# A change to a kernel

A Trainium2 kernel in Tile for eight cores. Each change is traced through the code before it is run; then its result is given, and at the end why.

## The inputs

From the reference program:

~~~python
D_MODEL = 4096
BATCH = 1
SEQ = 256
DEPTH = 1
HEAD_DIM = 128
N_HEADS = D_MODEL // HEAD_DIM
N_HEADS_A = N_HEADS // 2
N_HEADS_B = N_HEADS - N_HEADS_A
D_A = N_HEADS_A * HEAD_DIM
D_B = N_HEADS_B * HEAD_DIM
D_MIX = D_A + D_B
DILATED_PATTERNS = ((128, 1), (512, 4), (2048, 16))
Q_BLOCK = 128
NSA_KV_HEADS = 2
NSA_GROUP = N_HEADS_B // NSA_KV_HEADS
D_KV_B = NSA_KV_HEADS * HEAD_DIM
CMP_BLOCK = 32
CMP_STRIDE = 16
CMP_HIDDEN = 2 * HEAD_DIM
SLC_BLOCK = 64
SLC_TOP = 16
SLC_LOCAL = 2
WIN_B = 512
NORM_EPS = 1e-6
kernel_name = 'hybrid_dilated_nsa_block'
_drawn_inputs = setup_float32
def setup_float32(seed: int = 0) -> dict:
    key = jax.random.key(0)
    ks = jax.random.split(key, 14)
    d_in = sum(_in_widths())
    f = CMP_BLOCK * HEAD_DIM
    nrm = jax.random.normal
    return {
        'x': nrm(ks[0], (BATCH, SEQ, D_MODEL), jnp.float32),
        'norm_g': 1.0 + 0.02 * nrm(ks[1], (DEPTH, D_MODEL), jnp.float32),
        'w_in': nrm(ks[2], (DEPTH, D_MODEL, d_in), jnp.float32) * D_MODEL ** -0.5,
        'cmp_k_pe': 0.1 * nrm(ks[3], (DEPTH, CMP_BLOCK, HEAD_DIM), jnp.float32),
        'cmp_k_w1': nrm(ks[4], (DEPTH, f, CMP_HIDDEN), jnp.float32) * f ** -0.5,
        'cmp_k_w2': nrm(ks[5], (DEPTH, CMP_HIDDEN, HEAD_DIM), jnp.float32) * CMP_HIDDEN ** -0.5,
        'cmp_v_pe': 0.1 * nrm(ks[6], (DEPTH, CMP_BLOCK, HEAD_DIM), jnp.float32),
        'cmp_v_w1': nrm(ks[7], (DEPTH, f, CMP_HIDDEN), jnp.float32) * f ** -0.5,
        'cmp_v_w2': nrm(ks[8], (DEPTH, CMP_HIDDEN, HEAD_DIM), jnp.float32) * CMP_HIDDEN ** -0.5,
        'out_g_a': 1.0 + 0.02 * nrm(ks[9], (DEPTH, D_A), jnp.float32),
        'out_g_b': 1.0 + 0.02 * nrm(ks[10], (DEPTH, D_B), jnp.float32),
        'w_out': nrm(ks[11], (DEPTH, D_MIX, D_MODEL), jnp.float32) * D_MIX ** -0.5,
        'final_g': 1.0 + 0.02 * nrm(ks[12], (D_MODEL,), jnp.float32),
    }
def setup_float32(seed=0):
    import zlib
    import numpy as np
    out = dict(_drawn_inputs(seed))
    spreads = {}
    factors = {'norm_g': 3.205,
     'cmp_k_pe': 8.0,
     'out_g_a': 30.867,
     'out_g_b': 32.096,
     'final_g': 8.297,
     'cmp_v_pe': 5.465}
    for name, (base, spread) in spreads.items():
        noise = np.random.default_rng([zlib.crc32(name.encode()), seed]).standard_normal(out[name].shape)
        drawn = base * np.exp(spread * noise) if base else spread * noise
        out[name] = jnp.asarray(drawn.astype(out[name].dtype))
    for name, factor in factors.items():
        out[name] = (out[name] * factor).astype(out[name].dtype)
    return out
def setup_inputs():
    return {k: jnp.asarray(v).astype(jnp.bfloat16) for k, v in setup_float32(0).items()}
~~~

## The kernel

This version passes the check below.

~~~python
import math
import numpy as np
import concourse.bass as bass
from concourse import mybir
from concourse.libnrt import PhysicalAddress, get_dma_mask_from_physical, logical_to_physical_core_id
F32 = mybir.dt.float32
BF16 = mybir.dt.bfloat16
ALU = mybir.AluOpType
ACT = mybir.ActivationFunctionType
AX = mybir.AxisListType
ET = mybir.EngineType
NEG = -1.0e30
EPS = 1e-6
QA, KA, VA, ZA, QB, KV, ZB, GB = 0, 2048, 4096, 6144, 8192, 10240, 11776, 13824
CORES = ("core_a", "core_b", "hbm")
def input_shard_spec():
    return {
        "x": (None, None, CORES),
        "norm_g": (None, CORES),
        "cmp_k_pe": (None, CORES, None),
        "cmp_k_w1": (None, CORES, None),
        "cmp_v_pe": (None, CORES, None),
        "cmp_v_w1": (None, CORES, None),
        "out_g_a": (None, CORES),
        "out_g_b": (None, CORES),
        "w_out": (None, None, CORES),
        "final_g": (CORES,),
    }
def _slopes():
    sl = (2.0 ** (-8.0 * np.arange(1, 17) / 16)).astype(np.float32).reshape(8, 1, 2)
    return np.ascontiguousarray(np.broadcast_to(sl, (8, 128, 2)))
def kernel(tc, ins, outs):
    nc = tc.nc
    x, w_in, w_out, out = ins["x"], ins["w_in"], ins["w_out"], outs[0]
    sl_np = _slopes()
    sl_d = nc.inline_tensor(sl_np, name="slope_const")
    pe_, dve, act, pool, sp = nc.tensor, nc.vector, nc.scalar, nc.gpsimd, nc.sync
    groups = [list(range(8))]
    with (
        tc.sbuf_pool(name="sb", bufs=1) as sb,
        tc.sbuf_pool(name="wp", bufs=33) as wp,
        tc.sbuf_pool(name="tmp", bufs=3) as tp,
        tc.psum_pool(name="ps", bufs=8) as pp,
        tc.manual_schedule(),
    ):
        def bank(dt=F32):
            t = pp.tile([128, 512 if dt == F32 else 1024], dt, name="bank", tag="bank")
            return t
        xn = sb.tile([128, 2, 512], BF16, name="xn")
        ng = sb.tile([128, 4], BF16, name="ng")
        x_s = [sb.tile([128, 130 if p == 3 else 128], F32, name=f"x_s{p}") for p in range(4)]
        x_all = [sb.tile([128, 8, 130 if p == 3 else 128], F32, name=f"x_all{p}") for p in range(4)]
        idf = sb.tile([128, 128], F32, name="idf")
        idb = sb.tile([128, 128], BF16, name="idb")
        onesb = sb.tile([128, 128], BF16, name="onesb")
        rows = sb.tile([128, 128], BF16, name="rows")
        hg = sb.tile([128, 4, 128], BF16, name="hg")
        pc = sb.tile([128, 4, 128], BF16, name="pc")
        cols = sb.tile([128, 12], F32, name="cols")
        mA = sb.tile([128, 384], F32, name="mA")
        mC = sb.tile([128, 2, 15], F32, name="mC")
        cend = sb.tile([128, 2, 15], F32, name="cend")
        rvis = sb.tile([128, 2], F32, name="rvis")
        slp = sb.tile([128, 2], F32, name="slp")
        jrow = sb.tile([128, 384], F32, name="jrow")
        mB = sb.tile([128, 384], F32, name="mB")
        biasA = sb.tile([128, 2, 384], F32, name="biasA")
        biasB = sb.tile([128, 2, 384], F32, name="biasB")
        biasC = sb.tile([128, 2, 30], F32, name="biasC")
        warm = sb.tile([128, 512], BF16, name="warm")
        rr = sb.tile([128, 2], F32, name="rr")
        mhalf = sb.tile([128, 2], F32, name="mhalf")
        R = sb.tile([128, 256], F32, name="R")
        gates = sb.tile([128, 2, 6], F32, name="gates")
        w1 = sb.tile([128, 2, 4, 256], BF16, name="w1")
        w2 = sb.tile([128, 2, 2, 128], BF16, name="w2")
        gfr = sb.tile([128, 512], BF16, name="gfr")
        gfin = sb.tile([128, 512], BF16, name="gfin")
        gin = sb.tile([128, 4, 48], BF16, name="gin")
        g_s = sb.tile([128, 8, 12], F32, name="g_s")
        g_all = sb.tile([128, 8, 12], F32, name="g_all")
        kv_s = sb.tile([128, 2, 192], BF16, name="kv_s")
        kv_all = sb.tile([128, 2, 1536], BF16, name="kv_all")
        kvg = sb.tile([128, 2, 4, 128], BF16, name="kvg")
        kwT = sb.tile([128, 2, 256], BF16, name="kwT")
        cT = sb.tile([128, 2, 2, 272], BF16, name="cT")
        rl = sb.tile([128, 2, 4, 30], BF16, name="rl")
        h_s = sb.tile([128, 120], F32, name="h_s")
        h_all = sb.tile([128, 8, 120], F32, name="h_all")
        kcmpT = sb.tile([128, 15], BF16, name="kcmpT")
        vcmp = sb.tile([128, 128], BF16, name="vcmp")
        qbT = sb.tile([128, 2, 256], BF16, name="qbT")
        qaT = sb.tile([128, 2, 256], BF16, name="qaT")
        kaT = sb.tile([128, 2, 256], BF16, name="kaT")
        va = sb.tile([128, 2, 256], BF16, name="va")
        I32 = mybir.dt.int32
        cntA, dist, dmod = biasA[:, 1, :], biasA[:, 0, :].bitcast(I32), biasB[:].bitcast(I32)
        oT = sb.tile([128, 2, 256], F32, name="oT")
        hitA = oT[:].rearrange("p a c -> p (a c)")[:, 0:384]
        y_s = [sb.tile([128, 130], F32, name=f"y_s{i}") for i in range(4)]
        y_all = [sb.tile([128, 8, 130], F32, name=f"y_all{i}") for i in range(4)]
        rab = sb.tile([128, 2, 2], F32, name="rab")
        tmpo = sb.tile([128, 2, 512], F32, name="tmpo")
        ss_s = [sb.tile([128, 2 + i], F32, name=f"ss_s{i}") for i in range(2)]
        ss_all = [sb.tile([128, 8, 2 + i], F32, name=f"ss_all{i}") for i in range(2)]
        u_all = [sb.tile([128, 8, 128], F32, name=f"u_all{i}") for i in range(4)]
        shared = [t[:] for t in x_all] + [kv_all[:], h_all[:], g_all[:]] + [t[:] for t in y_all] + [t[:] for t in u_all] + [t[:] for t in ss_all]
        with tc.collective(replica_groups=groups, shared_outs=shared, sems=15) as cc:
            dve.memset(warm[:], 0.0)
            dve.memset(rows[:], 0.0)
            pool.memset(idf[:], 1.0)
            pool.affine_select(out=idf[:], in_=idf[:], pattern=[[-1, 128]], compare_op=ALU.is_equal,
                               fill=0.0, base=0, channel_multiplier=1)
            pool.tensor_copy(idb[:], idf[:])
            def after(inst, first, reason):
                tc.add_manual_dep(
                    inst.ins, first.ins.name,
                    mybir.DependencyInfo(mybir.DependencyClass.Sync, mybir.DependencyReason.DATA),
                    reason=reason)
            last = []
            DEPTH = 4
            def dma(out_ap, in_ap, paced=True):
                d = sp.dma_start(out=out_ap, in_=in_ap)
                if paced:
                    if len(last) >= DEPTH:
                        after(d, last[-DEPTH], "pace")
                    last.append(d)
                return d
            def kslice(t, i):
                return t.rearrange("(r q p) c -> q p r c", q=4, p=128)[i // 2, :, 4 * (i % 2):4 * (i % 2) + 4, :]
            def wtile():
                return wp.tile([128, 4, 262], BF16, name="wc", tag="wc")
            def wload(c0, i):
                t = wtile()
                dma(t[:, :, 0:256], kslice(w_in[0, :, bass.ds(c0, 256)], i))
                return t
            apid = act.partition_id()
            sp.dma_start(out=xn[:, :, 0:128], in_=x[0, :, 0:128].rearrange("(t p) c -> p t c", p=128))
            sp.dma_start(out=ng[:], in_=ins["norm_g"][0, :].rearrange("(k p) -> p k", p=128))
            sp.dma_start(out=xn[:, :, 128:512], in_=x[0, :, 128:512].rearrange("(t p) c -> p t c", p=128))
            pid = sp.partition_id()
            vpid = dve.partition_id()
            first = {ET.SP: sp.snap((8 - pid) >> 3)}
            vhalf = nc.s_assert_within(vpid >> 2, 0, 1, skip_runtime_bounds_check_because="core index is below 8")
            p512 = sp.snap(pid * 512)
            p256 = sp.snap(pid * 256)
            p192 = sp.snap(pid * 192 + (KV - 64))
            wA = [[wtile()], [], [], []]
            last.append(act.dma_start(out=wA[0][0][:, :, 0:256],
                                      in_=kslice(w_in[0, :, bass.ds(act.snap(apid * 256 + VA), 256)], 0)))
            qb0 = wtile()
            act.dma_start(out=qb0[:, 0:2, 0:256],
                          in_=kslice(w_in[0, :, bass.ds(act.snap(apid * 256 + QB), 256)], 0)[:, 0:2, :])
            row_loads = [(rows[0:2, :], ins["out_g_a"][0, :].rearrange("(k p) -> k p", p=128)),
                         (rows[2:4, :], ins["out_g_b"][0, :].rearrange("(k p) -> k p", p=128)),
                         (rows[4:8, :], ins["cmp_k_pe"][0, :, :]), (rows[8:12, :], ins["cmp_v_pe"][0, :, :])]
            wbank = bank()
            def warmup(n):
                for _ in range(n):
                    pe_.matmul(wbank[:], warm[:, 0:128], warm[:], start=True, stop=True)
            warmup(4)
            def xpiece(p):
                if p == 0:
                    txs = [bank(BF16), bank(BF16)]
                    for tt in range(2):
                        pe_.transpose(txs[tt][:, 0:128], xn[:, tt, 0:128], idb[:])
                    for tt in range(2):
                        ev = dve.tensor_tensor(out=x_s[0][:, tt * 64:(tt + 1) * 64].bitcast(BF16), in0=txs[tt][:, 0:128],
                                               in1=ng[:, 0:1].to_broadcast([128, 128]), op=ALU.mult)
                    return ev
                tx = bank(BF16)
                for tt in range(2):
                    pe_.transpose(tx[:, tt * 128:(tt + 1) * 128], xn[:, tt, p * 128:(p + 1) * 128], idb[:])
                return dve.tensor_tensor(out=x_s[p][:, 0:128].bitcast(BF16), in0=tx[:, 0:256],
                                         in1=ng[:, p:p + 1].to_broadcast([128, 256]), op=ALU.mult)
            ev0 = xpiece(0)
            warmup(1)
            for p in range(1, 4):
                xpiece(p)
            warmup(3)
            for tt in range(2):
                junk = tp.tile([128, 512], BF16, name="junk", tag="junk")
                act.activation(out=junk[:], in_=xn[:, tt, :], func=ACT.Square,
                               accum_out=x_s[3][:, 128 + tt:129 + tt])
            due = {}
            def bcast(i, dst, src, pat, dep=None, more=False, kind="repeat"):
                inc = cc.remote_dma_broadcast_einops(dst, src, remote_sem=cc.sems[i], **{kind: pat})
                if dep is not None:
                    after(cc.last_trigger, dep, "order on the DMA engines")
                due.setdefault(i, []).append((inc, dst))
                if not more:
                    cc.wait_inc(cc.sems[i], sum(n for n, _ in due[i]), acquire=[d for _, d in due[i]])
            for i in range(8):
                for a, c0 in enumerate((p256 + VA, p256 + QB, p256 + KA, p256 + QA)):
                    if i or a > 0:
                        if i == 0 and a == 1:
                            dma(qb0[:, 2:4, 0:256], kslice(w_in[0, :, bass.ds(c0, 256)], 0)[:, 2:4, :])
                            after(last[-1], ev0, "after the first piece")
                            wA[a].append(qb0)
                        elif i == 0:
                            t = wtile()
                            src = kslice(w_in[0, :, bass.ds(c0, 256)], 0)
                            dma(t[:, 0:2, 0:256], src[:, 0:2, :], False)
                            dma(t[:, 2:4, 0:256], src[:, 2:4, :])
                            wA[a].append(t)
                        else:
                            wA[a].append(wload(c0, i))
                        if i == 4 and a == 1:
                            dma(slp[:], sl_d[bass.ds(pid, 1), :, :].rearrange("o p c -> p (o c)"), False)
                        if i in (2, 3, 4, 5) and a == 3:
                            dma(*row_loads[i - 2], False)
                        if i == 3 and a == 2:
                            dma(gin[:], w_in[0, bass.ds(p512, 512), GB:GB + 48].rearrange("(q p) c -> p q c", p=128), False)
            def consts_0():
                pool.memset(onesb[:], 1.0)
                pool.memset(mhalf[:], -0.5)
                pool.memset(hg[:], 0.0)
                pool.memset(gfr[:], 0.0)
                pool.memset(pc[:], 0.0)
                pool.iota(jrow[:, 0:128], pattern=[[1, 128]], base=0, channel_multiplier=0,
                          allow_small_or_imprecise_dtypes=True)
                pool.iota(jrow[:, 128:384], pattern=[[1, 256]], base=0, channel_multiplier=0,
                          allow_small_or_imprecise_dtypes=True)
                pool.memset(mB[:], 0.0)
                pool.affine_select(out=mB[:, 0:128], in_=mB[:, 0:128], pattern=[[-1, 128]],
                                   compare_op=ALU.is_ge, fill=NEG, base=0, channel_multiplier=1)
                pool.affine_select(out=mB[:, 128:384], in_=mB[:, 128:384], pattern=[[-1, 256]],
                                   compare_op=ALU.is_ge, fill=NEG, base=128, channel_multiplier=1)
                pool.iota(dist[:, 0:128], pattern=[[-1, 128]], base=1024, channel_multiplier=1)
                pool.iota(dist[:, 128:384], pattern=[[-1, 256]], base=1024 + 128, channel_multiplier=1)
                pool.iota(cend[:], pattern=[[0, 2], [16, 15]], base=31, channel_multiplier=0,
                          allow_small_or_imprecise_dtypes=True)
                pool.memset(mC[:], 0.0)
                pool.affine_select(out=mC[:], in_=mC[:], pattern=[[128, 2], [-16, 15]], compare_op=ALU.is_ge, fill=NEG,
                                   base=-31, channel_multiplier=1)
                pool.memset(rvis[:], 1.0)
                pool.affine_select(out=rvis[:], in_=rvis[:], pattern=[[128, 2]], compare_op=ALU.is_ge, fill=0.0,
                                   base=-31, channel_multiplier=1)
            def xcast(p):
                bcast(p, x_all[p][:], x_s[p][:], "R p c -> S p R c", last_x[(0, 5, 12, 19)[p]] if p else None, more=(p == 3))
            last_x = list(last)
            xcast(0)
            consts_0()
            seqs = {"kv": [], "zb": [], "za": []}
            for i in range(8):
                seqs["kv"].append(wload(p192, i))
            dma(w2[:, 0], ins["cmp_k_w2"][0].rearrange("(p i) c -> p i c", i=2), False)
            dma(w1[:, 0], ins["cmp_k_w1"][0].rearrange("(i p) c -> p i c", p=128))
            dma(w1[:, 1], ins["cmp_v_w1"][0].rearrange("(i p) c -> p i c", p=128))
            for nm, off in (("za", ZA), ("zb", ZB)):
                for i in range(8):
                    seqs[nm].append(wload(p256 + off, i))
                    if nm == "za" and i == 3:
                        dma(w2[:, 1], ins["cmp_v_w2"][0].rearrange("(p i) c -> p i c", i=2), False)
            wo = []
            korder = [(br, h, r) for br in range(2) for h in range(2) for r in range(8)]
            for n in range(16):
                br, h, r = korder[2 * n]
                t = wtile()
                src = w_out[0, br * 2048:(br + 1) * 2048, :].rearrange("(r h p) c -> h p r c", h=2, p=128)
                dma(t[:].rearrange("p a b -> p (a b)")[:, 0:1024].rearrange("p (a b) -> p a b", a=2),
                    src[h, :, r:r + 2, :])
                wo.append(t)
                if n == 3:
                    dma(gfr[0:128:32, :], ins["final_g"][:].partition_broadcast(4), False)
            def xk(kt, lo=0, n=256):
                return x_all[kt // 8][:, kt % 8, lo // 2:(lo + n) // 2].bitcast(BF16)
            vap, qbp, kap, qap = ([bank(), bank()] for _ in range(4))
            def rms_scale(dst, src, n):
                dve.tensor_scalar(out=dst, in0=src, scalar1=1.0 / n, scalar2=EPS, op0=ALU.mult, op1=ALU.add)
                pool.tensor_tensor(out=dst, in0=dst, in1=mhalf[:, 0:dst.shape[1]], op=ALU.pow)
            diag = sb.tile([128, 2, 2, 128], BF16, name="diag")
            rhl = sb.tile([128, 2, 2], F32, name="rhl")
            rhb = sb.tile([128, 2], BF16, name="rhb")
            SC = 128.0 ** -0.5
            for i in range(8):
                for j in range(4):
                    for tt in range(2):
                        pe_.matmul(vap[tt][:, 0:256], xk(4 * i + j, tt * 128, 128), wA[0][i][:, j, 0:256],
                                   start=(4 * i + j == 0), stop=(4 * i + j == 31))
                if i == 1:
                    dve.tensor_scalar(out=cntA, in0=dist, scalar1=1024.0 + 128.0, scalar2=None, op0=ALU.is_le)
                    for n, m in enumerate((3, 15)):
                        dve.tensor_scalar(out=dmod[:, n, :], in0=dist, scalar1=m, scalar2=None, op0=ALU.bitwise_and)
                        dve.tensor_scalar(out=hitA, in0=dmod[:, n, :], scalar1=0.0, scalar2=None, op0=ALU.is_equal)
                        dve.tensor_tensor(out=cntA, in0=cntA, in1=hitA, op=ALU.add)
                    dve.tensor_scalar(out=mA[:], in0=cntA, scalar1=0.5, scalar2=NEG, op0=ALU.is_lt, op1=ALU.mult)
                    dve.tensor_tensor(out=mA[:], in0=mA[:], in1=mB[:], op=ALU.add)
                    for edge, step in ((1.5, math.log(2.0)), (2.5, math.log(1.5))):
                        dve.tensor_scalar(out=hitA, in0=cntA, scalar1=edge, scalar2=step, op0=ALU.is_gt, op1=ALU.mult)
                        dve.tensor_tensor(out=mA[:], in0=mA[:], in1=hitA, op=ALU.add)
                for a, dst in ((1, qbp), (2, kap), (3, qap)):
                    if i == 7 and a == 3:
                        cb = bank()
                        pe_.matmul(cb[:, 0:12], rows[:], idb[:, 0:12], start=True, stop=True)
                        act.activation(out=cols[:, 0:4], in_=cb[:, 0:4], func=ACT.Copy, scale=0.5)
                        act.activation(out=cols[:, 4:12], in_=cb[:, 4:12], func=ACT.Copy)
                        rp = bank()
                        for tt in range(2):
                            for p in range(2):
                                pe_.matmul(rp[:, tt * 128:(tt + 1) * 128], onesb[:], diag[:, p, tt, :],
                                           start=(p == 0), stop=(p == 1))
                    for j in range(4):
                        for h in range(2):
                            pe_.matmul(dst[h][:, 0:256], wA[a][i][:, j, h * 128:(h + 1) * 128], xk(4 * i + j),
                                       start=(4 * i + j == 0), stop=(4 * i + j == 31))
                    if i == 0 and a == 2:
                        for p in range(1, 4):
                            xcast(p)
                            if p == 1:
                                for t in u_all:
                                    pool.memset(t[:], 0.0)
                        act.activation(out=g_s[:].bitcast(BF16).rearrange("p s (q c) -> p s q c", q=4),
                                       in_=gin[:].rearrange("p q (s c) -> p s q c", s=8), func=ACT.Copy)
                        bcast(3, g_all[:], g_s[:], "R p S f -> S p R f", kind="rearrange")
                        for n in range(8):
                            pool.tensor_copy(seqs["kv"][n][:, :, 256:262],
                                             g_all[:, 4 * (n % 2):4 * (n % 2) + 4, 3 * (n // 2):3 * (n // 2) + 3].bitcast(BF16))
                    if i == 6 and a == 1:
                        dve.tensor_reduce(out=rr[:], in_=x_all[3][:, :, 128:130].rearrange("p r t -> p t r"),
                                          axis=AX.X, op=ALU.add)
                        rms_scale(rr[:], rr[:], 4096.0)
                        dve.tensor_copy(rhb[:], rr[:])
                        dve.tensor_copy(rhl[:, 0, :], rhb[:])
                        dve.tensor_tensor(out=rhl[:, 1, :], in0=rr[:], in1=rhl[:, 0, :], op=ALU.subtract)
                        for p in range(2):
                            for tt in range(2):
                                dve.tensor_scalar(out=diag[:, p, tt, :], in0=idb[:], scalar1=rhl[:, p, tt:tt + 1],
                                                  scalar2=None, op0=ALU.mult)
                        for h in range(2):
                            dve.scalar_tensor_tensor(out=biasB[:, h, :], in0=jrow[:], scalar=slp[:, h:h + 1], in1=mB[:],
                                                     op0=ALU.mult, op1=ALU.add)
                            dve.scalar_tensor_tensor(out=biasA[:, h, :], in0=jrow[:], scalar=slp[:, h:h + 1], in1=mA[:],
                                                     op0=ALU.mult, op1=ALU.add)
                            dve.scalar_tensor_tensor(out=biasC[:, h, :], in0=cend[:].rearrange("p t c -> p (t c)"), scalar=slp[:, h:h + 1],
                                                 in1=mC[:].rearrange("p t c -> p (t c)"), op0=ALU.mult, op1=ALU.add)
                    if i == 7 and a == 1:
                        for tt in range(2):
                            act.activation(out=va[:, tt, :], in_=vap[tt][:, 0:256], func=ACT.Copy, scale=rr[:, tt:tt + 1])
            dve.tensor_copy(R[:], rp[:, 0:256])
            for h in range(2):
                for dst, src, sc in ((qaT, qap, SC), (kaT, kap, 1.0)):
                    dve.scalar_tensor_tensor(out=dst[:, h, :], in0=src[h][:, 0:256], scalar=sc, in1=R[:],
                                             op0=ALU.mult, op1=ALU.mult)
            for h in range(2):
                dve.scalar_tensor_tensor(out=qbT[:, h, :], in0=qbp[h][:, 0:256], scalar=SC, in1=R[:],
                                         op0=ALU.mult, op1=ALU.mult)
            kvp = []
            def kv_k(i):
                for tt in range(2) if i == 0 else ():
                    kvp.append(bank())
                for kt in range(4 * i, 4 * i + 4):
                    for tt in range(2):
                        pe_.matmul(kvp[tt][:, 0:198], xk(kt, tt * 128, 128), seqs["kv"][i][:, kt % 4, 64:262],
                                   start=(kt == 0), stop=(kt == 31))
            def z_k(nm, box, *chunks):
                for i in chunks:
                    for h in range(2) if i == 0 else ():
                        box[h] = bank()
                    for kt in range(4 * i, 4 * i + 4):
                        for h in range(2):
                            pe_.matmul(box[h][:, 0:256], seqs[nm][i][:, kt % 4, h * 128:(h + 1) * 128],
                                       xk(kt), start=(kt == 0), stop=(kt == 31))
            def s_stage(qT, kT):
                ps = bank()
                pe_.matmul(ps[:, 0:128], qT[:, 0:128], kT[:, 0:128], start=True, stop=True)
                pe_.matmul(ps[:, 128:384], qT[:, 128:256], kT, start=True, stop=True)
                return ps
            def m_stage(ps, bias):
                m = tp.tile([128, 8], F32, name="mm", tag="mm", bufs=7)
                e = tp.tile([128, 384], BF16, name="ee", tag="ee", bufs=6)
                for i, (lo, hi) in enumerate(((0, 128), (128, 384))):
                    t = tp.tile([128, 256], F32, name="sc", tag="sc", bufs=4)
                    dve.tensor_tensor_reduce(out=t[:, 0:hi - lo], in0=ps[:, lo:hi], in1=bias[:, lo:hi], scale=-1.0,
                                             scalar=3.0e38, op0=ALU.add, op1=ALU.min, accum_out=m[:, i:i + 1])
                    act.activation(out=e[:, lo:hi], in_=t[:, 0:hi - lo], func=ACT.Exp, bias=m[:, i:i + 1], scale=-1.0,
                                   accum_out=m[:, 2 + i:3 + i])
                return e, m
            def g_stage(em, gate):
                e, m = em
                p = tp.tile([128, 384], BF16, name="pt", tag="pt", bufs=6)
                dve.reciprocal(out=m[:, 4:6], in_=m[:, 2:4])
                for i, (lo, hi) in enumerate(((0, 128), (128, 384))):
                    if gate is None:
                        dve.tensor_scalar(out=p[:, lo:hi], in0=e[:, lo:hi], scalar1=m[:, 4 + i:5 + i], scalar2=None,
                                          op0=ALU.mult)
                    else:
                        dve.tensor_scalar(out=p[:, lo:hi], in0=e[:, lo:hi], scalar1=m[:, 4 + i:5 + i], scalar2=gate(i),
                                          op0=ALU.mult, op1=ALU.mult)
                return p
            def t_stage(p):
                t = bank(BF16)
                for i in range(3):
                    dst = (0, 1, 2)[i]
                    pe_.transpose(t[:, dst * 128:(dst + 1) * 128], p[:, i * 128:(i + 1) * 128], idb[:])
                pT = tp.tile([128, 384], BF16, name="pT", tag="pT", bufs=6)
                act.activation(out=pT[:], in_=t[:, 0:384], func=ACT.Copy)
                return pT
            def pv_stage(po, pT, v0, v1, first, lastp):
                pe_.matmul(po[:, 0:256], v0, pT[:, 0:256], start=first, stop=False, skip_group_check=True)
                pe_.matmul(po[:, 128:256], v1, pT[:, 256:384], start=False, stop=lastp, skip_group_check=True)
            zab, zbb = {}, {}
            gr = sb.tile([128, 2, 6], F32, name="gr")
            def finish_o(idx, po):
                if idx < 2:
                    dve.tensor_copy(oT[:, idx, :], po[:, 0:256])
                sq = tp.tile([128, 256], BF16, name="sq", tag="sq", bufs=2)
                act.activation(out=sq[:], in_=po[:, 0:256], func=ACT.Square)
                return sq
            def ss_stage(idx, sq):
                s = bank()
                for tt in range(2):
                    pe_.matmul(s[:, tt:tt + 1], sq[:, tt * 128:(tt + 1) * 128], onesb[:, 0:1], start=True, stop=True)
                dve.tensor_copy(y_s[idx][:, 128:130], s[:, 0:2])
            def z_act(box, h):
                zs = tp.tile([128, 256], F32, name="zs", tag="zs", bufs=2)
                dve.tensor_tensor(out=zs[:], in0=box[h][:, 0:256], in1=R[:], op=ALU.mult)
                th = tp.tile([128, 256], F32, name="th", tag="th", bufs=2)
                act.activation(out=th[:], in_=zs[:], func=ACT.Tanh, scale=0.5)
                return zs, th
            def z_out(idx, zt, o, eng):
                zs, th = zt
                y, gcol = y_s[idx][:, 0:128].bitcast(BF16), cols[:, idx:idx + 1]
                if eng is dve:
                    dve.scalar_tensor_tensor(out=th[:], in0=th[:], scalar=1.0, in1=zs[:], op0=ALU.add, op1=ALU.mult)
                    dve.scalar_tensor_tensor(out=y, in0=o, scalar=gcol, in1=th[:], op0=ALU.mult, op1=ALU.mult)
                else:
                    eng.tensor_scalar(out=th[:], in0=th[:], scalar1=1.0, scalar2=gcol, op0=ALU.add, op1=ALU.mult)
                    eng.tensor_tensor(out=th[:], in0=th[:], in1=zs[:], op=ALU.mult)
                    eng.tensor_tensor(out=y, in0=th[:], in1=o, op=ALU.mult)
                bcast((6, 13, 7, 8)[idx], y_all[idx][:], y_s[idx][:], "R p c -> S p R c")
            def pv_b(psT, pwT, pcT):
                po = bank()
                pv_stage(po, psT, kvg[:, 0, 1, :], kvg[:, 1, 1, :], True, False)
                pv_stage(po, pwT, kvg[:, 0, 3, :], kvg[:, 1, 3, :], False, False)
                pe_.matmul(po[:, 0:256], vcmp[:], pcT, start=False, stop=True, skip_group_check=True)
                return po
            def c_stage():
                ps = bank()
                for h in range(2):
                    for tt in range(2):
                        pe_.matmul(ps[:, (2 * h + tt) * 15:(2 * h + tt) * 15 + 15], qbT[:, h, tt * 128:(tt + 1) * 128],
                                   kcmpT[:], start=True, stop=True)
                t = sb.tile([128, 4, 15], F32, name="tc")
                mc = sb.tile([128, 3, 4], F32, name="mc")
                ec = sb.tile([128, 4, 15], F32, name="ec")
                dve.tensor_tensor(out=t[:].rearrange("p a c -> p (a c)"), in0=ps[:, 0:60],
                                  in1=biasC[:].rearrange("p h c -> p (h c)"), op=ALU.add)
                dve.tensor_reduce(out=mc[:, 0, :], in_=t[:], axis=AX.X, op=ALU.max)
                dve.tensor_tensor(out=t[:], in0=t[:], in1=mc[:, 0, :].unsqueeze(2).to_broadcast([128, 4, 15]),
                                  op=ALU.subtract)
                act.activation(out=ec[:], in_=t[:], func=ACT.Exp)
                dve.tensor_reduce(out=mc[:, 1, :], in_=ec[:], axis=AX.X, op=ALU.add)
                dve.reciprocal(out=mc[:, 2, :], in_=mc[:, 1, :])
                dve.tensor_tensor(out=mc[:, 2, :].rearrange("p (h t) -> p h t", h=2),
                                  in0=mc[:, 2, :].rearrange("p (h t) -> p h t", h=2),
                                  in1=gates[:].rearrange("p t (h b) -> p h t b", h=2)[:, :, :, 0], op=ALU.mult)
                dve.tensor_tensor(out=pc[:, :, 0:15], in0=ec[:], in1=mc[:, 2, :].unsqueeze(2).to_broadcast([128, 4, 15]),
                                  op=ALU.mult)
                return pc
            def ct_stage(pc):
                t = bank(BF16)
                for i in range(4):
                    pe_.transpose(t[:, i * 128:(i + 1) * 128], pc[:, i, :], idb[:])
                pcT = sb.tile([128, 512], BF16, name="pcT")
                act.activation(out=pcT[:], in_=t[:, 0:512], func=ACT.Copy)
                return pcT
            gate = lambda h, b: (lambda tt: gates[:, tt, h * 3 + b:h * 3 + b + 1])
            kv_k(0)
            kv_k(1)
            sa0 = s_stage(qaT[:, 0, :], kaT[:, 0, :])
            ea0 = m_stage(sa0, biasA[:, 0])
            kv_k(2)
            kv_k(3)
            sa1 = s_stage(qaT[:, 1, :], kaT[:, 1, :])
            ea1 = m_stage(sa1, biasA[:, 1])
            pa0 = g_stage(ea0, None)
            for i in range(4, 8):
                kv_k(i)
            pa1 = g_stage(ea1, None)
            for tt in range(2):
                kvcopy = act.activation(out=kv_s[:, tt, :], in_=kvp[tt][:, 0:192], func=ACT.Copy, scale=rr[:, tt:tt + 1])
                dve.tensor_scalar(out=gr[:, tt, :], in0=kvp[tt][:, 192:198], scalar1=rr[:, tt:tt + 1],
                                  scalar2=None, op0=ALU.mult)
            after(last[48], kvcopy, "after the keys and values")
            bcast(4, kv_all[:].rearrange("p a (r c) -> p a r c", r=8), kv_s[:], "R p a c -> S p a R c")
            act.activation(out=gates[:], in_=gr[:], func=ACT.Tanh, scale=0.5)
            dve.tensor_scalar(out=gates[:], in0=gates[:], scalar1=0.5, scalar2=0.5, op0=ALU.mult, op1=ALU.add)
            g0v = gates[:].rearrange("p t (h b) -> p t h b", h=2)[:, :, :, 0]
            dve.tensor_tensor(out=g0v, in0=g0v, in1=rvis[:].unsqueeze(2).to_broadcast([128, 2, 2]), op=ALU.mult)
            z_k("za", zab, 0)
            pa0T = t_stage(pa0)
            pa1T = t_stage(pa1)
            z_k("za", zab, 1)
            po = bank()
            pv_stage(po, pa0T, va[:, 0, 0:128], va[:, 1, 0:128], True, True)
            sqa0 = finish_o(0, po)
            z_k("za", zab, 2)
            po = bank()
            pv_stage(po, pa1T, va[:, 0, 128:256], va[:, 1, 128:256], True, True)
            sqa1 = finish_o(1, po)
            z_k("za", zab, 3)
            vgrp = dve.snap(vhalf * 128)
            kvv = kv_all[:].rearrange("p t (i c) -> p t i c", c=256)
            for tt in range(2):
                dve.tensor_copy(kvg[:, tt], kvv[:, tt, 2:6, bass.ds(vgrp, 128)])
            tk2 = bank(BF16)
            for a, c in ((0, 0), (1, 2)):
                for tt in range(2):
                    pe_.transpose(tk2[:, a * 256 + tt * 128:a * 256 + (tt + 1) * 128], kvg[:, tt, c, :], idb[:])
            act.activation(out=kwT[:].rearrange("p a t -> p (a t)"), in_=tk2[:, 0:512], func=ACT.Copy)
            tkv = [bank(BF16), bank(BF16)]
            for kvi in range(2):
                for g in range(2):
                    for tt in range(2):
                        c0 = kvi * 256 + g * 128
                        pe_.transpose(tkv[kvi][:, g * 256 + tt * 128:g * 256 + (tt + 1) * 128],
                                      kv_all[:, tt, c0:c0 + 128], idb[:])
            dve.tensor_copy(cT[:, 0, :, 0:256], tkv[0][:, 0:512].rearrange("p (g t) -> p g t", g=2))
            act.activation(out=cT[:, 1, :, 0:256], in_=tkv[1][:, 0:512].rearrange("p (g t) -> p g t", g=2), func=ACT.Copy)
            vl = dve.snap(vpid * 4)
            for kvi in range(2):
                dve.tensor_tensor(out=rl[:, kvi].rearrange("p i (g c) -> p g i c", g=2),
                                  in0=cT[:, kvi, :, bass.ds(vl, 240)].rearrange("p g (c s) -> p g s c", s=16)[:, :, 0:4, :],
                                  in1=cols[:, 4 + kvi * 4:8 + kvi * 4].unsqueeze(1).unsqueeze(3).to_broadcast([128, 2, 4, 15]),
                                  op=ALU.add)
            z_k("za", zab, 4)
            ss0 = s_stage(qbT[:, 0, :], kwT[:, 0, :])
            es0 = m_stage(ss0, biasB[:, 0])
            hp = bank()
            for kvi in range(2):
                for half in range(2):
                    o0 = (kvi * 2 + half) * 30
                    for i in range(4):
                        pe_.matmul(hp[:, o0:o0 + 30], w1[:, kvi, i, half::2], rl[:, kvi, i, :],
                                   start=(i == 0), stop=(i == 3))
            hcopy = dve.tensor_copy(h_s[:], hp[:, 0:120])
            after(last[54], hcopy, "after the hidden layer")
            bcast(5, h_all[:], h_s[:], "R p c -> S p R c")
            ss_stage(0, sqa0)
            ss_stage(1, sqa1)
            sw0 = s_stage(qbT[:, 0, :], kwT[:, 1, :])
            ew0 = m_stage(sw0, biasB[:, 0])
            z_k("za", zab, 5)
            ss1 = s_stage(qbT[:, 1, :], kwT[:, 0, :])
            es1 = m_stage(ss1, biasB[:, 1])
            sw1 = s_stage(qbT[:, 1, :], kwT[:, 1, :])
            ew1 = m_stage(sw1, biasB[:, 1])
            z_k("za", zab, 6, 7)
            hh = sb.tile([128, 4, 15], F32, name="hh")
            vg15 = dve.snap(vhalf * 15)
            dve.tensor_reduce(out=hh[:], in_=h_all[:].rearrange("p r (a c) -> p a c r", a=4)[:, :, bass.ds(vg15, 15), :],
                              axis=AX.X, op=ALU.add)
            h2 = sb.tile([128, 4, 15], F32, name="h2")
            dve.tensor_tensor(out=h2[:], in0=hh[:], in1=hh[:], op=ALU.mult)
            dve.tensor_scalar(out=h2[:], in0=h2[:], scalar1=0.044715, scalar2=1.0, op0=ALU.mult, op1=ALU.add)
            dve.tensor_tensor(out=h2[:], in0=h2[:], in1=hh[:], op=ALU.mult)
            act.activation(out=h2[:], in_=h2[:], func=ACT.Tanh, scale=0.7978845608028654)
            ps0 = g_stage(es0, gate(0, 1))
            dve.scalar_tensor_tensor(out=hg[:, :, 0:15], in0=h2[:], scalar=1.0, in1=hh[:], op0=ALU.add, op1=ALU.mult)
            pw0 = g_stage(ew0, gate(0, 2))
            zt0 = z_act(zab, 0)
            zt1 = z_act(zab, 1)
            z_out(0, zt0, oT[:, 0, :], pool)
            z_out(1, zt1, oT[:, 1, :], pool)
            z_k("zb", zbb, 0)
            z_k("zb", zbb, 1)
            cp = bank()
            for half in range(2):
                pe_.matmul(cp[:, 0:15], w2[:, 0, half, :], hg[:, half, 0:15], start=(half == 0), stop=(half == 1))
            for half in range(2):
                pe_.matmul(cp[:, 128:256], hg[:, 2 + half, :], w2[:, 1, half, :], start=(half == 0), stop=(half == 1))
            dve.tensor_scalar(out=kcmpT[:], in0=cp[:, 0:15], scalar1=0.5, scalar2=None, op0=ALU.mult)
            dve.tensor_scalar(out=vcmp[:], in0=cp[:, 128:256], scalar1=0.5, scalar2=None, op0=ALU.mult)
            ps1 = g_stage(es1, gate(1, 1))
            pw1 = g_stage(ew1, gate(1, 2))
            ps0T = t_stage(ps0)
            pw0T = t_stage(pw0)
            z_k("zb", zbb, 2)
            pc = c_stage()
            z_k("zb", zbb, 3)
            ps1T = t_stage(ps1)
            pw1T = t_stage(pw1)
            z_k("zb", zbb, 4)
            z_k("zb", zbb, 5)
            pcT = ct_stage(pc)
            z_k("zb", zbb, 6)
            pb0 = pv_b(ps0T, pw0T, pcT[:, 0:256])
            sqb0 = finish_o(2, pb0)
            pb1 = pv_b(ps1T, pw1T, pcT[:, 256:512])
            sqb1 = finish_o(3, pb1)
            z_k("zb", zbb, 7)
            ss_stage(2, sqb0)
            ss_stage(3, sqb1)
            zt2 = z_act(zbb, 0)
            zt3 = z_act(zbb, 1)
            z_out(2, zt2, pb0[:, 0:256], dve)
            z_out(3, zt3, pb1[:, 0:256], dve)
            def branch_scale(br):
                s4 = tp.tile([128, 2, 2], F32, name="s4", tag="s4", bufs=2)
                for h in range(2):
                    v = y_all[br * 2 + h][:, :, 128:130]
                    dve.tensor_reduce(out=s4[:, h, :], in_=v.rearrange("p r t -> p t r"), axis=AX.X, op=ALU.add)
                dve.tensor_tensor(out=rab[:, br, :], in0=s4[:, 0, :], in1=s4[:, 1, :], op=ALU.add)
                rms_scale(rab[:, br, :], rab[:, br, :], 2048.0)
            def oproj(br, outs_, hs=(0, 1), rs=range(8), first=True):
                for h in hs:
                    for r in rs:
                        n = (br * 2 + h) * 8 + r
                        wt = wo[n // 2][:].rearrange("p a b -> p (a b)")[:, (n % 2) * 512:(n % 2) * 512 + 512]
                        for tt, dst, lo, hi in outs_:
                            pe_.matmul(dst[:, 0:hi - lo], y_all[br * 2 + h][:, r, tt * 64:(tt + 1) * 64].bitcast(BF16),
                                       wt[:, lo:hi], start=(first and h == 0 and r == 0), stop=(h == 1 and r == 7))
            cuts = ((0, 0, 256), (0, 256, 512), (1, 0, 256), (1, 256, 448), (1, 448, 512))
            ssc = (0, 1, 0, 1, 2)
            moved = ((0, 0, 256), (0, 256, 512), (1, 0, 256), (1, 256, 512))
            psem = (10, 11, 12, 14)
            def cut_of(i, r):
                return u_all[i][:, r, :]
            def to_rank0(tt, before, later):
                ss_inc = None
                for arm in tc.SwitchCoreId([ET.Pool]):
                    rank = arm.logical % 8
                    root = PhysicalAddress.from_phys(
                        logical_to_physical_core_id(arm.logical - rank, arm.node_id_4), node_id=arm.node_id_4)
                    def piece(i):
                        cc.remote_dma(cut_of(i, rank), cut_of(i, 0), remote_sem=cc.sems[psem[i]], pid=root.pnc,
                                      routing_id=root.rid,
                                      dma_engine_mask=get_dma_mask_from_physical(arm.pa.phys, root.phys))
                    if rank:
                        piece(before)
                    ss_inc = cc.remote_dma_broadcast_einops(ss_all[tt][:], ss_s[tt][:], remote_sem=cc.sems[9 + 3 * tt],
                                                            repeat="R p c -> S p R c")
                    if rank:
                        piece(later)
                        if tt:
                            cc.wait_inc(cc.sems[12], ss_inc, acquire=[ss_all[1][:]])
                    else:
                        inc = 0
                        for k in range(1, 8):
                            peer = logical_to_physical_core_id(arm.logical + k, arm.node_id_4)
                            inc += bin(get_dma_mask_from_physical(peer, root.phys)).count("1")
                        cc.wait_inc(cc.sems[psem[before]], inc + tt * ss_inc,
                                    acquire=[cut_of(before, slice(1, 8))] + [ss_all[1][:]] * tt)
                        cc.wait_inc(cc.sems[psem[later]], inc, acquire=[cut_of(later, slice(1, 8))])
                if not tt:
                    cc.wait_inc(cc.sems[9], ss_inc, acquire=[ss_all[0][:]])
            us = {}
            hl = mB[:, 0:64].bitcast(BF16).rearrange("p (a c) -> p a c", a=2)
            rinv = mB[:, 64:65]
            def split_last():
                tt, lo, hi = cuts[4]
                dve.tensor_scalar(out=hl[:, 0, :], in0=tmpo[:, tt, lo:hi], scalar1=rinv, scalar2=None, op0=ALU.mult)
                dve.scalar_tensor_tensor(out=hl[:, 1, :], in0=tmpo[:, tt, lo:hi], scalar=rinv, in1=hl[:, 0, :],
                                         op0=ALU.mult, op1=ALU.subtract)
            def square_last():
                tt, lo, hi = cuts[4]
                junk = tp.tile([128, 512], BF16, name="junk", tag="junk")
                act.activation(out=junk[:, 0:hi - lo], in_=accb[4][:, 0:hi - lo], func=ACT.Square,
                               scale=rab[:, 1, tt:tt + 1], accum_out=ss_s[tt][:, 2:3])
            def gain_last():
                tt, lo, hi = cuts[4]
                v = cut_of(3, 0).bitcast(BF16)
                dve.tensor_tensor(out=v[:, 0:lo - 256], in0=us[tt][:, 256:lo], in1=gfin[:, 256:lo], op=ALU.mult)
                dve.scalar_tensor_tensor(out=v[:, lo - 256:256], in0=accb[4][:, 0:hi - lo], scalar=rab[:, 1, tt:tt + 1],
                                         in1=gfin[:, lo:hi], op0=ALU.mult, op1=ALU.mult)
            def mix(i):
                tt, lo, hi = cuts[i]
                n = hi - lo
                if tt not in us:
                    us[tt] = tp.tile([128, 512], F32, name="u", tag="u", bufs=2)
                dve.scalar_tensor_tensor(out=us[tt][:, lo:hi], in0=accb[i][:, 0:n], scalar=rab[:, 1, tt:tt + 1],
                                         in1=tmpo[:, tt, lo:hi], op0=ALU.mult, op1=ALU.add)
            def square(i):
                tt, lo, hi = cuts[i]
                n = hi - lo
                junk = tp.tile([128, 512], BF16, name="junk", tag="junk")
                act.activation(out=junk[:, 0:n], in_=us[tt][:, lo:hi], func=ACT.Square, accum_out=ss_s[tt][:, ssc[i]:ssc[i] + 1])
            def square_dve(i):
                tt, lo, hi = cuts[i]
                n = hi - lo
                junk = tp.tile([128, 512], BF16, name="junk", tag="junk")
                dve.tensor_tensor_reduce(out=junk[:, 0:n], in0=us[tt][:, lo:hi], in1=us[tt][:, lo:hi], scale=1.0, scalar=0.0,
                                         op0=ALU.mult, op1=ALU.add, accum_out=ss_s[tt][:, ssc[i]:ssc[i] + 1])
            def gain(i, eng=dve):
                tt, lo, hi = moved[i]
                eng.tensor_tensor(out=cut_of(i, 0).bitcast(BF16), in0=us[tt][:, lo:hi],
                                  in1=gfin[:, lo:hi], op=ALU.mult)
            def tail1(i):
                mix(i)
                square(i)
                gain(i)
            epst = sb.tile([128, 1], F32, name="epst")
            seen = sb.tile([128, 8], F32, name="seen")
            rt = sb.tile([128, 2, 4], F32, name="rt")
            def root(tt):
                dve.tensor_reduce(out=rt[:, tt, 1:2], in_=ss_all[tt][:], axis=AX.XY, op=ALU.add)
                act.activation(out=rt[:, tt, 2:3], in_=rt[:, tt, 1:2], func=ACT.Sqrt, scale=1.0 / 4096.0, bias=epst[:])
            def recip(tt):
                dve.reciprocal(out=rt[:, tt, 3:4], in_=rt[:, tt, 2:3])
            def put(tt, half, r0, n, on_act=False):
                v = u_all[2 * tt + half][:, r0:r0 + n, :].bitcast(BF16)
                if on_act:
                    act.activation(out=v, in_=v, func=ACT.Copy, scale=rt[:, tt, 3:4])
                else:
                    dve.tensor_scalar(out=v, in0=v, scalar1=rt[:, tt, 3:4], scalar2=None, op0=ALU.mult)
            def store(tt, half, r0, n):
                v = u_all[2 * tt + half][:, r0:r0 + n, :].bitcast(BF16)
                stores.append((out[0, tt * 128:(tt + 1) * 128, :].rearrange("p (r c) -> p r c", r=8)
                               [:, r0:r0 + n, half * 256:half * 256 + 256], v))
            stores = []
            acca = [bank(), bank()]
            accb = [bank() for _ in range(5)]
            def part(i, hs=(0, 1)):
                tt, lo, hi = cuts[i]
                if i == 4:
                    for p in range(2):
                        pe_.matmul(accb[4][:, 0:hi - lo], idb[:], hl[:, p, :], start=(p == 0), stop=False)
                oproj(1, ((tt, accb[i], lo, hi),), hs, first=(i < 4))
            def plus_x(tt):
                dve.scalar_tensor_tensor(out=tmpo[:, tt, :], in0=acca[tt][:], scalar=rab[:, 0, tt:tt + 1],
                                         in1=xn[:, tt, :], op0=ALU.mult, op1=ALU.add)
            a_both = ((0, acca[0], 0, 512), (1, acca[1], 0, 512))
            oproj(0, a_both, (0,))
            oproj(0, a_both, (1,), range(6))
            oproj(0, a_both[:1], (1,), range(6, 8))
            dve.stream_shuffle(gfin[:], gfr[:], [0] * 32)
            branch_scale(0)
            dve.memset(epst[:], EPS)
            act.activation(out=rt[:, 0, 0:1], in_=epst[:], func=ACT.Sqrt)
            branch_scale(1)
            dve.reciprocal(out=rinv, in_=rab[:, 1, 1:2])
            plus_x(0)
            part(0, (0,))
            part(1, (0,))
            part(0, (1,))
            tail1(0)
            part(1, (1,))
            tail1(1)
            to_rank0(0, 0, 1)
            oproj(0, a_both[1:], (1,), range(6, 8))
            plus_x(1)
            root(0)
            split_last()
            part(2)
            recip(0)
            put(0, 0, 4, 4)
            put(0, 0, 0, 4, on_act=True)
            mix(2)
            square(2)
            put(0, 1, 0, 2, on_act=True)
            gain(2)
            part(3)
            mix(3)
            square_dve(3)
            part(4)
            square_last()
            gain_last()
            to_rank0(1, 2, 3)
            put(0, 1, 2, 2, on_act=True)
            put(0, 1, 4, 4)
            root(1)
            act.copy(seen[:, 7:8], u_all[2][:, 1:2, 0])
            recip(1)
            put(1, 0, 6, 2)
            put(1, 0, 2, 4)
            put(1, 0, 0, 2, on_act=True)
            put(1, 1, 4, 4)
            put(1, 1, 0, 4)
            for piece in ((0, 0, 4, 4), (0, 0, 0, 4), (0, 1, 0, 4), (0, 1, 4, 4),
                          (1, 0, 6, 2), (1, 0, 0, 6), (1, 1, 0, 8)):
                store(*piece)
            for arm in tc.Switch(first, 2):
                if arm == 1:
                    for dst, src in stores:
                        sp.dma_start(out=dst, in_=src)
~~~

## The check

Each version is built for the chip and then run in the instruction-level simulator with its race detector on. The run must end, and the outputs must be finite and agree with the reference within bounds. A version can fail by a data race, a semaphore race, a deadlock, NaN or inf, wrong values, a read of memory that it has not written, or a refusal by the build. The simulator fills memory that was never written with NaN and refuses most reads of bytes that still belong to an earlier tile. Tile gives a tile its slot at its first write; tiles of one tag take their slots in the order in which the code first writes them, while other ready work may be reordered; a deadlock over slots is found when the kernel is built. The race detector takes semaphore waits and drains, with what follows from them, as order. Queue order serves between TensorE's matmuls and transposes, except in the row-tile case below; on another engine it does not order a compute instruction's write after an earlier compute instruction's read, whatever the distance. It also counts as data races, when nothing orders them, two engines on one PSUM bank and 32-partition quadrant, reads included; two matmuls from different row tiles of one tiling mode into one bank and quadrant; and two Pool instructions in which different Q7 cores both read or both write the same 16 partitions, the cores being counted from each operand's start partition. A wait on an engine's compute instruction covers its earlier compute instructions. Most reads of SBUF or PSUM bytes last written under another tensor's name are refused, padding included.

## Change 1, to the kernel above

~~~diff
--- before.py
+++ after.py
@@ -141,6 +141,7 @@
             pid = sp.partition_id()
             vpid = dve.partition_id()
             first = {ET.SP: sp.snap((8 - pid) >> 3)}
+            vfirst, afirst = dve.snap((8 - vpid) >> 3), act.snap((8 - apid) >> 3)
             vhalf = nc.s_assert_within(vpid >> 2, 0, 1, skip_runtime_bounds_check_because="core index is below 8")
             p512 = sp.snap(pid * 512)
             p256 = sp.snap(pid * 256)
@@ -740,15 +741,19 @@
             to_rank0(0, 0, 1)
             oproj(0, a_both[1:], (1,), range(6, 8))
             plus_x(1)
-            root(0)
             split_last()
+            for arm in tc.Switch({ET.DVE: vfirst, ET.Activation: afirst}, 2):
+                if arm == 1:
+                    root(0)
+                    recip(0)
+                    put(0, 0, 4, 4)
+                    put(0, 0, 0, 4, on_act=True)
             part(2)
-            recip(0)
-            put(0, 0, 4, 4)
-            put(0, 0, 0, 4, on_act=True)
             mix(2)
             square(2)
-            put(0, 1, 0, 2, on_act=True)
+            for arm in tc.Switch({ET.Activation: afirst}, 2):
+                if arm == 1:
+                    put(0, 1, 0, 2, on_act=True)
             gain(2)
             part(3)
             mix(3)
~~~

### Trace

1. The diff, hunk by hunk.
 - Hunk 1 adds two registers: `vfirst` on the DVE from `vpid`, and `afirst` on ACT from `apid`.
 - Hunk 2a moves `root(0)` behind `split_last()` and puts it, with `recip(0)`, `put(0, 0, 4, 4)` and `put(0, 0, 0, 4, on_act=True)`, in arm 1 of a DVE and ACT `Switch`. These touch `ss_all[0]`, `rt[:, 0, 1:4]` and `u_all[0]`.
 - Hunk 2b moves that group ahead of `part(2)` and puts `put(0, 1, 0, 2, on_act=True)` in an ACT-only `Switch`. This touches `u_all[1]` rows 0 and 1.
 - No tile shape, tag, PSUM bank or collective semaphore index changes.

2. Register values. `(8 - vpid) >> 3` gives 8 >> 3 = 1 for core 0, 7 >> 3 = 0 for core 1, 4 >> 3 = 0 for core 4 and 1 >> 3 = 0 for core 7. It is the same expression as `first = {ET.SP: sp.snap((8 - pid) >> 3)}`. `apid = act.partition_id()` and `vpid = dve.partition_id()` both stand above the new line, so each register is built from its own engine's id. DVE and ACT therefore agree: arm 1 on core 0, arm 0 on cores 1 to 7. Disagreement between the two engines of one switch is ruled out.

3. What arm 1 holds. `root(0)`: a DVE reduce of `ss_all[0]` into `rt[:, 0, 1:2]`, then an ACT Sqrt into `rt[:, 0, 2:3]`. `recip(0)`: DVE, into `rt[:, 0, 3:4]`. `put(0, 0, 4, 4)`: DVE on `u_all[0]` rows 4 to 7. `put(0, 0, 0, 4, on_act=True)`: ACT on rows 0 to 3. Only DVE and ACT instructions appear, and both are named in the switch dict. The second switch holds one ACT instruction and names ACT. No engine issues inside a switch that it does not enter.

4. Does core 0 still have its inputs? `to_rank0(0, 0, 1)` stands before the switch. It waits on `cc.sems[9]` with `acquire=[ss_all[0][:]]`, and on rank 0 on `psem[0]` = 10 and `psem[1]` = 11, acquiring rows 1 to 7 of `u_all[0]` and `u_all[1]`. Row 0 of each comes from `gain(0)` and `gain(1)`. `epst` is set by `dve.memset(epst[:], EPS)`. All of that precedes the arm in program order, and the accesses are to tracked tiles. On core 0 the arm has everything it reads.

5. Does moving the group past `split_last()` and `part(2)` clash? `split_last()` reads `tmpo[:, 1, 448:512]` and `rinv` and writes `hl`, a view of `mB`. `part(2)` is matmuls into `accb[2]` from `y_all` and `wo`. Neither shares bytes with `rt`, `u_all[0]` or `ss_all[0]`. `rab[:, 1, 1:2]` is read by `rinv`'s reciprocal earlier. No new overlap arises here.

6. On cores 1 to 7, is a wait removed with the skipped puts? The earlier `put(0, 0, 0, 4)` overwrote row 0 of `u_all[0]`, the source of `piece(0)`'s remote DMA. With the arm skipped, that write is gone on those cores, so there is one write fewer against an outgoing transfer. `cc.wait_inc(cc.sems[9], ...)` stays outside any arm, so the incoming broadcast is still waited for. How the switch balances engine semaphores for a skipped arm is left out of the printed lines; it is not guessed at.

7. The remaining readers of what arm 1 writes. `rt[:, 0, 3:4]` is read by every `put(0, ...)`:
 - `put(0, 0, 4, 4)` and `put(0, 0, 0, 4)`, in the first switch;
 - `put(0, 1, 0, 2)`, in the second switch;
 - `put(0, 1, 2, 2, on_act=True)` and `put(0, 1, 4, 4)`, after `to_rank0(1, 2, 3)`, in unchanged lines and outside any switch.

 The last two therefore run on all eight cores.

8. Who writes `rt[:, 0, 3:4]` on cores 1 to 7? `rt = sb.tile([128, 2, 4], F32, name="rt")` is never memset. Writes to it: `act.activation(out=rt[:, 0, 0:1], ...)` touches column 0 of half 0 only. `root(0)` writes columns 1 and 2, `recip(0)` column 3, all three now only on core 0. `root(1)` and `recip(1)` write `rt[:, 1, ...]` and come later anyway. The pool `sb` has `bufs=1` and each name is its own tag, so no other tile fills this slot. On core 1, and likewise 4 and 7, the four bytes per partition at `rt[:, 0, 3]` have no writer.

9. By hand on core 1. First switch: arm 0, nothing. `mix(2)`, `square(2)`. Second switch: arm 0. `gain(2)` through `to_rank0(1, 2, 3)`. Next, ACT runs `put(0, 1, 2, 2, on_act=True)`: `act.activation(out=v, in_=v, func=ACT.Copy, scale=rt[:, tt, 3:4])` with tt = 0, v = `u_all[1][:, 2:4, :]`. The data operand is the zeros of `pool.memset(t[:], 0.0)`; the scale is read from unwritten bytes, which the simulator holds as NaN. The Trainium skill's ScalarE page gives the affine `out = func(scale * in + bias)`, so 0 times NaN is NaN. Then DVE `put(0, 1, 4, 4)` multiplies rows 4 to 7 by the same `rt[:, 0, 3:4]`.

10. Could this stay harmless because only core 0 stores? The stores are under `if arm == 1` of `tc.Switch(first, 2)`, and `u_all[1]` rows 2 to 7 of cores 1 to 7 are never sent: `piece(i)` sends `cut_of(i, 0)` to `cut_of(i, rank)`, row 0 only. So the NaN does not travel to `out`, and the final values on core 0 look right. The check, however, counts a read of memory that the version has not written as a failure in itself, and the reads are executed on seven cores on every schedule. Output values do not excuse them.

11. The other half on the same cores: `root(1)`, `recip(1)` and the `put(1, ...)` group are unswitched and run on all cores, with `ss_all[1]` acquired on non-zero ranks by `if tt: cc.wait_inc(cc.sems[12], ...)`. That half keeps its scale. `seen` copies `u_all[2][:, 1:2, 0]`, written by the memset. These lines give no second fault.

12. Ranking. The certain fault is the read of `rt[:, 0, 3:4]` on cores 1 to 7 by the two unswitched puts, whose only writer now sits in core 0's arm. It precedes any comparison of outputs. A build complaint about two-engine switches has no printed support. The forecast is a refusal over memory never written, first met at ACT's `put(0, 1, 2, 2, on_act=True)` or DVE's `put(0, 1, 4, 4)`.

Verdict before the run: it reads memory that it has not written, or goes out of bounds (chance of passing: 8 in 100).

### Result

The version read memory that it had not written, or went out of bounds.

~~~text
concourse.bass_interp.WorkerFailure: Worker process crashed during simulation: 3 (exit code 1), 4 (exit code 1), 5 (exit code 1), 6 (exit code 1), 7 (exit code 1), 8 (exit code 1)
Worker 3 raised RuntimeError: Attempt to read data for sbuf tensor rt_1239 (id: 212) accessed memory that's uninitialized
(The other workers' errors are in this exception's `raised`, and on stderr.)
~~~

## Trying a fix

Steps 7 to 9 found it: `rt_1239` is the tile `rt`, and Worker 3's error fits the unswitched `put(0, 1, 2, 2, on_act=True)` or `put(0, 1, 4, 4)`. A repair must confine both puts to core 0, where `recip(0)` runs; a memset of `rt` would only hide needless work.

~~~diff
--- before.py
+++ after.py
@@ -763,6 +763,8 @@
             gain_last()
             to_rank0(1, 2, 3)
-            put(0, 1, 2, 2, on_act=True)
-            put(0, 1, 4, 4)
+            for arm in tc.Switch({ET.DVE: vfirst, ET.Activation: afirst}, 2):
+                if arm == 1:
+                    put(0, 1, 2, 2, on_act=True)
+                    put(0, 1, 4, 4)
             root(1)
             act.copy(seen[:, 7:8], u_all[2][:, 1:2, 0])
~~~

Every read of `rt[:, 0, 3:4]` then stands in arm 1 with its writer, and `root(1)` and `recip(1)` still feed the other half on all cores. The new risk is a third switch on DVE and ACT, with its waits on slots 10, 11 and the earlier arm's results. The earlier crash may have hidden a race there. The same form of switch was already built, so a pass is more likely. Chance of passing: 80 in 100.

The patched version passed the check.

The run confirms that the third switch builds and that the reads are gone (the patched version was not run on a chip). It cures the fault and extends the change, giving up no part of it. "A repair must confine both puts to core 0" is too strong: `root(0)` and `recip(0)` outside the arm would also supply the scale. Of "slots 10, 11", only slot 11 concerns the third switch: slot 10 announces rows of `u_all[0]`, which neither of its puts touches. `root(1)`, `recip(1)` and the `put(1, ...)` group still run on all eight cores.

## Why change 1 failed

The rule, from the task's check and the message: a version can fail by a read of memory that it has not written, used or not. Before the change the two puts were safe because `recip(0)` ran on every core.

By the code only the checker objects: the affected rows 2 to 7 of `u_all[1]` on cores 1 to 7 are neither sent nor stored. No chip run is shown (not run).

The trace in hindsight. The forecast was right, by the true cause. Steps 7 and 8 decided it.

Step 4 misreads `cc.wait_inc`, and step 6 does not say when its count is waited for. Step 4 says of `to_rank0(0, 0, 1)` "It waits on `cc.sems[9]`"; the call by default executes nothing, and later accesses to the buffers in `acquire=` wait. The conclusion for core 0 stands, since the arm reads those buffers. Step 6 says that the broadcast is still waited for because the `cc.wait_inc(cc.sems[9], ...)` line stays outside any arm. On cores 1 to 7 the only later reader of `ss_all[0]`, `root(0)`, is skipped, so the count is waited for only at the end of the kernel, where every announced count is.

Recounted, the register values hold. Step 10's count of seven cores follows from the code; the message lists six workers and does not explain its numbering or the absent one. The NaN product in step 9 is not confirmed by a run. Step 6 left the skipped arm's semaphores open; the patched version keeps both switches and adds a third, and the check accepted them together.

To carry over. When a computation is moved into an arm that only some cores take, list every later reader of what it wrote and check that each is in an arm taken by the same cores or has another writer on the remaining cores.
